# A change to a kernel

A Trainium2 kernel in raw Bass. Each change is traced through the code before it is run; then its result is given, and at the end why.

## The inputs

From the reference program:

~~~python
D_MODEL = 1024
BATCH = 1
SEQ = 1024
DEPTH = 2
GRID_W = 64
CTX_LEN = 256
HEAD_DIM = 64
BRANCH_W = D_MODEL // 2
MIX_W = 2 * BRANCH_W
NA_HEADS = BRANCH_W // HEAD_DIM
NA_WIN_ROWS = 8
NA_WIN_COLS = 16
GQA_HEADS = BRANCH_W // HEAD_DIM
GQA_KV_HEADS = 2
GQA_GROUP = GQA_HEADS // GQA_KV_HEADS
GQA_KV_W = GQA_KV_HEADS * HEAD_DIM
ROPE_THETA = 10000.0
ROPE_FREQS = HEAD_DIM // 4
Q_BLOCK = 128
RWKV_HEADS = BRANCH_W // HEAD_DIM
DECAY_LORA = 32
ICLR_LORA = 32
HY_WIDTH = BRANCH_W
HY_ORDER = 2
HY_POS_BANDS = 16
HY_POS_DIM = 1 + 2 * HY_POS_BANDS
HY_FILTER_HIDDEN = 64
HY_DECAY_TARGET = 1e-2
HY_FAST_DECAY_PCT = 0.3
HY_SLOW_DECAY_PCT = 1.5
NORM_EPS = 1e-6
RWKV_GN_EPS = 64e-5
N_ATTN_LAYERS = (DEPTH + 1) // 2
N_REC_LAYERS = DEPTH // 2
ATTN_SPLITS = (BRANCH_W, BRANCH_W, BRANCH_W, BRANCH_W, BRANCH_W, GQA_KV_W, GQA_KV_W, BRANCH_W)
ATTN_IN = 6 * BRANCH_W + 2 * GQA_KV_W
RWKV_SHIFT_W = 3 * BRANCH_W + 2 * DECAY_LORA + 2 * ICLR_LORA
DEPTH_2 = 1
CHUNK = 128
def setup_inputs(seed=0):
    out = dict(first_inputs(seed))
    for name, value in second_inputs(seed + 1).items():
        if name != "x":
            out[name + "_2"] = value
    return out
def setup_inputs(seed=0):
    import zlib
    import numpy as np
    out = dict(_drawn_inputs(seed))
    spreads = {}
    factors = {'gqa_q_gain': 6.051,
     'gqa_k_gain': 5.809,
     'rwkv_w_up': 3.58,
     'rwkv_gn_w': 4.69,
     'rwkv_gn_b': 3.771}
    for name, (base, spread) in spreads.items():
        noise = np.random.default_rng([zlib.crc32(name.encode()), seed]).standard_normal(out[name].shape)
        drawn = base * np.exp(spread * noise) if base else spread * noise
        out[name] = jnp.asarray(drawn.astype(out[name].dtype))
    for name, factor in factors.items():
        out[name] = (out[name] * factor).astype(out[name].dtype)
    return out
~~~

## The kernel

This version passes the check below. Parts that the changes do not touch are left out, as marked.

~~~python
from contextlib import ExitStack
import numpy as np
import concourse.bass as bass
from concourse import mybir
F32 = mybir.dt.float32
ACT = mybir.ActivationFunctionType
ALU = mybir.AluOpType
AX = mybir.AxisListType
P = 128
D = 1024
KT = D // P
LAT = 1024
CTX = 256
TOK = LAT + CTX
LT = LAT // P
CT = CTX // P
HD = 64
HEADS = 8
HW = HEADS * HD
# ... lines 20 to 31 left out
class Stage:
    def __init__(self, nc, name):
        self.nc, self.name, self.stack, self.sems, self.n = nc, name, ExitStack(), [], 0
    def __enter__(self):
        return self
    def sb(self, name, shape, dt=F32, side="left"):
        return self.stack.enter_context(self.nc.sbuf_tensor(f"{self.name}_{name}", shape, dt, side=side))
    def ps(self, name, shape=(P, 512), dt=F32):
        return self.stack.enter_context(self.nc.psum_tensor(f"{self.name}_{name}", list(shape), dt))
# ... lines 41 to 119 left out
def norm_stage(nc, name, ident, tiles, xT, x_of, y_of=None, gate=None, y_row=None, z_row=None, z_out=None,
               modA=None, modB=None):
# ... lines 122 to 131 left out
        loaded = [st.sem(f"loaded{p}") for p in range(2)]
        row_in = st.sem("row_in")
        z_ready, ss_ready, ms_ready, rt_ready, xn_ready, trans, evac, stored, dve_seq, zz = (st.sem(n) for n in (
            "z_ready", "ss_ready", "ms_ready", "rt_ready", "xn_ready", "trans", "evac", "stored", "dve_seq", "zz"))
# ... lines 136 to 236 left out
        stored = [st.sem(f"stored{r}") for r in range(R)]
# ... lines 238 to 306 left out
        loaded = [st.sem(f"loaded{p}") for p in range(2)]
        gains_in, ss_ready, ms_ready, rt_ready, roped, trans, evac_a, evac_v, stored, dve_seq = (st.sem(n) for n in (
            "gains_in", "ss_ready", "ms_ready", "rt_ready", "roped", "trans", "evac_a", "evac_v", "stored", "dve_seq"))
# ... lines 310 to 392 left out
def attention_stage(nc, name, ident, loops, K, nk, units, loads, NLOAD, kv_shared, o_out, window=None, causal=None):
# ... lines 394 to 420 left out
        loaded = [st.sem(f"loaded{s}") for s in range(2)]
        scored, maxed, probs, trans, turned, summed, normed, stored, dve_seq, bias_ready = (st.sem(n) for n in (
            "scored", "maxed", "probs", "trans", "turned", "summed", "normed", "stored", "dve_seq", "bias_ready"))
# ... lines 424 to 426 left out
            tl = units[x]["tiles"]
# ... lines 428 to 494 left out
                                mm = pe.matmul(po[w % 2][:, 0:HD], probT[w % 2][:, t, :], v[ks][:, u["tiles"][t], :],
                                               start=(t == 0), stop=(t == len(u["tiles"]) - 1))
# ... lines 497 to 566 left out
        zeroed, filled, stored = (st.sem(n) for n in ("zeroed", "filled", "stored"))
# ... lines 568 to 649 left out
        loaded = [st.sem(f"loaded{p}") for p in range(2)]
# ... lines 651 to 690 left out
NF = 9
C = 64
NCH = TOK // C
CCH = CTX // C
# ... lines 695 to 697 left out
        zeroed, stored = st.sem("zeroed"), st.sem("stored")
# ... lines 699 to 708 left out
def rwkv_feature_stage(nc, ap, ident, U2, FE, segments):
    with Stage(nc, "feat") as st:
# ... lines 711 to 746 left out
        for tiles, row0, out0 in segments:
            with nc.Fori(0, tiles) as i:
                with nc.Block() as block:
                    @block.sync
                    def _(sp):
                        for a in range(3):
# ... lines 753 to 761 stand in the diff
                        nc.scalar.activation(lora[:, 0:64], s[:, 1536:1600], ACT.Tanh)
                        nc.scalar.copy(lora[:, 64:128], s[:, 1600:1664]).then_inc(tanh, 1)
                        act.wait_ge(trans, 1)
                        nc.scalar.copy(loraT[:, :], pt[:, 0:P]).then_inc(turned, 1)
                        nc.scalar.copy(f[:, 0, :], s[:, 0:512])
# ... lines 767 to 774 left out
                    def _(pe):
                        pe.wait_ge(tanh, 1)
                        pe.transpose(pt[:, 0:P], lora[:, :], ident[:, :]).then_inc(trans, 1)
                        pe.wait_ge(turned, 1)
# ... lines 779 to 782 left out
                    def _(dve):
# ... lines 784 to 804 left out
                        for d in range(2):
                            dve.tensor_scalar(f[:, 3 + 3 * d, :], z[:, d, :], -float(np.exp(-0.5)), None, ALU.mult)
                            link(dve.tensor_tensor(f[:, 5 + 3 * d, :], f[:, 2, :], z[:, 2 + d, :], ALU.mult))
                            link(dve.scalar_tensor_tensor(out=z[:, 2 + d, :], in0=z[:, 2 + d, :], scalar=-1.0, in1=ka_row[:, :], op0=ALU.add, op1=ALU.mult))
                            link(dve.scalar_tensor_tensor(out=f[:, 4 + 3 * d, :], in0=z[:, 2 + d, :], scalar=1.0, in1=k, op0=ALU.add, op1=ALU.mult))
# ... lines 810 to 844 stand in the diff
                sp.dma_start(tri[:, :, :], ap["tri"]).then_inc(const_in, 16)
                sp.dma_start(lev[:, :, :, :], ap["lev"]).then_inc(const_in, 16)
                sp.dma_start(lev0[:, :, :], ap["lev0"]).then_inc(const_in, 16)
                sp.dma_start(keep[:, :, :, :], ap["keep"]).then_inc(const_in, 16)
                sp.wait_ge(const_in, 64)
            @block.vector
            def _(dve):
# ... lines 852 to 1061 stand in the diff
        lev[:, 0, n] = same & (s // b < t // b)
        lev[:, 1, n] = same & (s // b > t // b)
    lev0 = -np.stack([lev[:, 0, 0].T, lev[:, 1, 0].T], 1)
    return tri, keep, lev, np.ascontiguousarray(lev0)
# ... lines 1066 to 1069 left out
def hyena_conv3_stage(nc, ap, U2, HX):
    W3 = 3 * HW
    with Stage(nc, "conv3") as st:
# ... lines 1073 to 1075 left out
        const_in, stored = st.sem("const_in"), st.sem("stored")
        loaded = [st.sem(f"loaded{p}") for p in range(2)]
        done = [st.sem(f"done{p}") for p in range(2)]
        seq = [st.sem(f"seq{p}") for p in range(2)]
# ... lines 1080 to 1115 left out
def hyena_stage(nc, ap, HX, O):
    with Stage(nc, "hy") as st:
        z = st.sb("z", [P, LT, HW])
        with Stage(nc, "hyp") as sr:
# ... lines 1120 to 1124 left out
            KS = st.sb("KS", [P, 2, 8, HW])
            YS = st.sb("YS", [P, 2, 8, HW])
# ... lines 1127 to 1130 left out
def hyena_filters(nc, ap, HX, z, plus, minus, rk, Kn):
    TWO_PI_HI, TWO_PI_LO = 6.28125, float(2 * np.pi - 6.28125)
    MAGIC = 12582912.0
    with Stage(nc, "hyf") as sf:
# ... lines 1135 to 1145 left out
        ones = sf.sb("ones", [P, P])
# ... lines 1147 to 1151 left out
        small_in, set_, hid_mm, reduced, sine, taps_mm, taps_out, squared, sums, root, seq, z_in, nyq = (sf.sem(n) for n in names)
# ... lines 1153 to 1262 left out
        bank = [ss.ps(f"bank{i}") for i in range(6)]
        f_in = [ss.sem(f"f_in{b}") for b in range(2)]
        k_mm, k_out, z_mm, z_out, seq = (ss.sem(n) for n in ("k_mm", "k_out", "z_mm", "z_out", "seq"))
# ... lines 1266 to 1358 left out
def hyena_inverse(nc, ap, order, HX, YS, z, O):
    with Stage(nc, f"inv{order}") as st:
# ... lines 1361 to 1367 left out
        mm_done, out, stored, seq = (st.sem(n) for n in ("mm_done", "out", "stored", "seq"))
# ... lines 1369 to 1373 left out
        with nc.Fori(0, LT // 2) as m:
            with nc.Block() as block:
# ... lines 1376 to 1393 left out
                def _(dve):
                    link = Linked(dve, seq)
                    for b in range(2):
# ... lines 1397 to 1402 left out
                        dve.tensor_tensor(zt if O is None else tb, tb, x[b][:, :].unsqueeze(1), ALU.mult).then_inc(out, 1)
# ... lines 1404 to 1426 left out
def rwkv_readout_stage(nc, ap, FE, Y, O):
    GN_EPS = 64e-5
    with Stage(nc, "read") as st:
# ... lines 1430 to 1434 left out
        const_in, ms_ready, rt_ready, centred, squared, done, stored = (st.sem(n) for n in (
            "const_in", "ms_ready", "rt_ready", "centred", "squared", "done", "stored"))
        loaded = [st.sem(f"loaded{p}") for p in range(2)]
        bonus_in = [st.sem(f"bonus_in{p}") for p in range(2)]
        seq, pseq = st.sem("seq"), st.sem("pseq")
# ... lines 1440 to 1445 left out
                sp.wait_ge(const_in, 48)
        with nc.Fori(0, LT // 2) as i:
# ... lines 1448 to 1460 stand in the diff
                    sp.wait_ge(stored, 32)
                @block.scalar
# ... lines 1463 to 1468 left out
                def heads(x):
                    return x.rearrange("p (h d) -> p h d", d=HD)
                @block.gpsimd
                def _(pool):
# ... lines 1473 to 1479 stand in the diff
                        link(pool.tensor_scalar(f[p][:, 2, :], f[p][:, 2, :], 0.5, None, ALU.mult))
                @block.vector
# ... lines 1482 to 1488 stand in the diff
                        link(dve.tensor_scalar(m[p][:, 0, :], m[p][:, 0, :], 1.0 / HD, None, ALU.mult))
                        dve.tensor_tensor(heads(yy), heads(yy), m[p][:, 0, :].unsqueeze(2).to_broadcast([P, HEADS, HD]), ALU.subtract).then_inc(centred, 1)
                        dve.wait_ge(pseq, 4 * p + 4)
                        link(dve.tensor_reduce(m[p][:, 2, :], heads(f[p][:, 2, :]), AX.X, ALU.add))
                        link(dve.tensor_tensor(heads(f[p][:, 1, :]), heads(f[p][:, 1, :]), m[p][:, 2, :].unsqueeze(2).to_broadcast([P, HEADS, HD]), ALU.mult))
# ... lines 1494 to 1503 left out
def forget_stage(nc, ap, U3, keep):
    with Stage(nc, "forget") as st:
# ... lines 1506 to 1508 left out
        tri = st.sb("tri", [P, P])
        ones = st.sb("ones", [P, P])
        pc = st.ps("pc")
        loaded, x_ready, exped, lns, lf, mm_done, seq = (st.sem(n) for n in ("loaded", "x_ready", "exped", "lns", "lf", "mm_done", "seq"))
        with nc.Block() as block:
            @block.sync
            def _(sp):
                sp.dma_start(f[:, :, :], U3[:, 2560:2568].rearrange("(n p) h -> p n h", p=P)).then_inc(loaded, 16)
                sp.dma_start(b[:, :], ap["b_forget_2"][0].partition_broadcast(P)).then_inc(loaded, 16)
                sp.dma_start(tri[:, :], ap["tri128"]).then_inc(loaded, 16)
            @block.scalar
            def _(act):
                act.wait_ge(x_ready, 1)
                nc.scalar.activation(g[:, :, :], g[:, :, :], ACT.Exp).then_inc(exped, 1)
# ... lines 1523 to 1525 left out
            def _(dve):
# ... lines 1527 to 1534 left out
                dve.tensor_tensor(f[:, :, :], f[:, :, :], g[:, :, :], ALU.subtract).then_inc(lf, 1)
# ... lines 1536 to 1538 left out
            def _(pe):
                pe.wait_ge(lf, 1)
                pe.wait_ge(loaded, 48)
                pe.wait_ge(seq, 1)
# ... lines 1543 to 1553 left out
        loaded = [st.sem(f"loaded{p}") for p in range(2)]
        filled = [st.sem(f"filled{p}") for p in range(2)]
        trans, evac, stored = (st.sem(n) for n in ("trans", "evac", "stored"))
# ... lines 1557 to 1625 left out
        tri = st.sb("tri", [P, P])
# ... lines 1627 to 1630 left out
        const_in, trans, gelu, centred, squared, ms_ready, rt_ready, v_ready, mixed, done, stored, seq = (st.sem(n) for n in (
            "const_in", "trans", "gelu", "centred", "squared", "ms_ready", "rt_ready", "v_ready", "mixed", "done", "stored", "seq"))
        loaded = [st.sem(f"loaded{p}") for p in range(2)]
# ... lines 1634 to 1707 left out
def merge_stage(nc, ident, O, xT, gain):
    with Stage(nc, "merge") as st:
# ... lines 1710 to 1714 left out
        loaded = [st.sem(f"loaded{p}") for p in range(2)]
        ss_ready, ms_ready, rt_ready, scaled, trans, evac, seq = (st.sem(n) for n in ("ss_ready", "ms_ready", "rt_ready", "scaled", "trans", "evac", "seq"))
        with nc.Fori(0, LT // 2) as i:
            with nc.Block() as block:
# ... lines 1719 to 1749 left out
                def _(pe):
                    for n in range(4):
                        pe.wait_ge(scaled, n + 1)
# ... lines 1753 to 1816 left out
def build(nc, ap, out, scratch, part="ab"):
    U1 = scratch("U1", (TOK, ATTN_IN))
    QT = scratch("QT", (13 * P, TOK))
    REP = scratch("REP", (HEADS, PADR, HD, P))
    O1 = scratch("O1", (TOK, D))
# ... lines 1822 to 1828 stand in the diff
    Y2 = scratch("Y2", (LAT, D))
    H0 = scratch("H0", (LAT, D))
    U3 = scratch("U3", (LAT, BLK_IN))
    QF = scratch("QF", (2 * HEADS, KF, LAT))
    O3 = scratch("O3", (LAT, D))
# ... lines 1834 to 1840 left out
    with Stage(nc, "main") as st:
        ident = st.sb("ident", [P, P])
# ... lines 1843 to 1845 left out
        with nc.Block() as block:
            @block.sync
            def _(sp):
                sp.dma_start(ident[:, :], ap["ident"]).then_inc(const_in, 16)
                for g, (src, lo, hi) in enumerate((("pre_mix_gain_2", 0, 8), ("pre_ffn_gain_2", 0, 8), ("out_norm_a_gain_2", 0, 4), ("out_norm_b_gain_2", 4, 8))):
                    to = {0: 0, 1: 2, 2: 1, 3: 1}[g]
                    sp.dma_start(gains[:, to, lo:hi], cols(ap[src][0]), allow_slow_non_contiguous=True).then_inc(const_in, 16)
# ... lines 1853 to 1911 left out
def constants():
    tri, keep, lev, lev0 = scan_constants()
    feats, window, dft, idft, alt = hyena_constants()
    s, t = np.meshgrid(np.arange(P), np.arange(P), indexing="ij")
    return dict(ident=np.eye(P, dtype=np.float32), rope=rope_table(), window_mask=window_mask(), tri=tri, keep=keep, lev=lev, lev0=lev0,
                hy_feats=feats, hy_window=window, dft=dft, idft=idft, alternate=alt,
                tri128=(s <= t).astype(np.float32),
                causal_mask=np.where(s >= t, 0.0, -1e30).astype(np.float32))
# ... lines 1920 to 1940 left out
~~~

## The check

Each version is built for the chip and then run in the instruction-level simulator with its race detector on. The run must end, and the outputs must be finite and agree with the reference within bounds. A version can fail by a data race, a semaphore race, a deadlock, NaN or inf, wrong values, a read of memory that it has not written, or a refusal by the build. The simulator fills memory that was never written with NaN and refuses most reads of bytes that still belong to an earlier tile.

## Change 1, to the kernel above

~~~diff
--- before.py
+++ after.py
@@ -753,9 +753,11 @@
                             src = U2[row0 + a - 1:row0 + a - 1 + tiles * P, 0:RW].rearrange("(n p) d -> n p d", p=P)
                             sp.dma_start(u[a][:, :], src[i]).then_inc(loaded, 16)
                         sp.wait_ge(done, 1)
-                        dst = FE[out0:out0 + tiles * P, :, :].rearrange("(n p) f d -> n p f d", p=P)
-                        sp.dma_start(dst[i], f[:, :, :]).then_inc(stored, 16)
-                        sp.wait_ge(stored, 16)
+                        dst = FE[out0:out0 + tiles * P].rearrange("(n p) b (x d) -> n p b x d", p=P, d=HD)
+                        heads = f[:, :, :].rearrange("p f (a b d) -> p b (f a) d", b=2, d=HD)
+                        for b in range(2):
+                            sp.dma_start(dst[i][:, b], heads[:, b]).then_inc(stored, 16)
+                        sp.wait_ge(stored, 32)
                     @block.scalar
                     def _(act):
                         act.wait_ge(shifted, 1)
@@ -810,35 +812,38 @@
                         dve.sem_inc(done, 1)
                 st.clear()
 def rwkv_scan_stage(nc, ap, ident, FE, Y):
-    W = HEADS * C
+    NP2 = HEADS // 2
+    W = NP2 * P
     LEV = 6
     with Stage(nc, "scan") as st:
-        tri = st.sb("tri", [C, 4, C])
-        lev = st.sb("lev", [C, 2, LEV, C])
-        lev0 = st.sb("lev0", [C, 2, C])
-        keep = st.sb("keep", [C, 2, 2, C])
-        ones = st.sb("ones", [C, 1])
-        S = [st.sb(f"S{d}", [C, W]) for d in range(2)]
-        F = [st.sb(f"F{d}", [C, 6, W]) for d in range(2)]
-        ex = [st.sb(f"ex{d}", [C, 3, W]) for d in range(2)]
-        eT = [st.sb(f"eT{d}", [C, HEADS]) for d in range(2)]
-        q4 = [st.sb(f"q4{d}", [C, 4, W]) for d in range(2)]
-        AR = [st.sb(f"AR{d}", [C, HEADS, 2, C]) for d in range(2)]
-        KB = [st.sb(f"KB{d}", [C, 2, W]) for d in range(2)]
-        GB = [st.sb(f"GB{d}", [C, HEADS, 2, C]) for d in range(2)]
-        GK = [st.sb(f"GK{d}", [C, HEADS, 2, C]) for d in range(2)]
-        X = [st.sb(f"X{d}", [C, LEV, W]) for d in range(2)]
-        T = [st.sb(f"T{d}", [C, W]) for d in range(2)]
-        TT = [st.sb(f"TT{d}", [C, W]) for d in range(2)]
-        Pm = [st.sb(f"Pm{d}", [C, W]) for d in range(2)]
-        Wm = [st.sb(f"Wm{d}", [C, W]) for d in range(2)]
-        Un = [st.sb(f"Un{d}", [C, W]) for d in range(2)]
-        Yo = [st.sb(f"Yo{d}", [C, W]) for d in range(2)]
-        bank = [[st.ps(f"bank{d}{b}", (C, 512)) for b in range(4)] for d in range(2)]
+        tri = st.sb("tri", [P, 4, P])
+        lev = st.sb("lev", [P, 2, LEV, P])
+        lev0 = st.sb("lev0", [P, 2, P])
+        keep = st.sb("keep", [P, 2, 2, P])
+        ones = st.sb("ones", [P, P])
+        S = [st.sb(f"S{d}", [P, W]) for d in range(2)]
+        F = [[st.sb(f"F{d}{c}", [P, 6, NP2, C]) for c in range(2)] for d in range(2)]
+        ex = [st.sb(f"ex{d}", [P, 3, NP2, C]) for d in range(2)]
+        eT = [st.sb(f"eT{d}", [P, W]) for d in range(2)]
+        LW = [st.sb(f"LW{d}", [P, NP2, P]) for d in range(2)]
+        V = [st.sb(f"V{d}", [P, NP2, P]) for d in range(2)]
+        q4 = [st.sb(f"q4{d}", [P, 4, NP2, P]) for d in range(2)]
+        AR = [st.sb(f"AR{d}", [P, NP2, 2, P]) for d in range(2)]
+        KB = [st.sb(f"KB{d}", [P, 2, W]) for d in range(2)]
+        GB = [st.sb(f"GB{d}", [P, NP2, 2, P]) for d in range(2)]
+        GK = [st.sb(f"GK{d}", [P, NP2, 2, P]) for d in range(2)]
+        X = [st.sb(f"X{d}", [P, LEV, W]) for d in range(2)]
+        T = [st.sb(f"T{d}", [P, W]) for d in range(2)]
+        TT = [st.sb(f"TT{d}", [P, W]) for d in range(2)]
+        Pm = [st.sb(f"Pm{d}", [P, W]) for d in range(2)]
+        Wm = [st.sb(f"Wm{d}", [P, W]) for d in range(2)]
+        Un = [st.sb(f"Un{d}", [P, W]) for d in range(2)]
+        Yo = [st.sb(f"Yo{d}", [P, NP2, P]) for d in range(2)]
+        bank = [[st.ps(f"bank{d}{b}") for b in range(4)] for d in range(2)]
         const_in, cleared = st.sem("const_in"), st.sem("cleared")
         e = [{n: st.sem(f"{n}{d}") for n in (
-            "loaded", "sums", "exps", "scaled", "turned", "turned_a", "turned_v", "grams", "masked", "levels", "mb", "t0",
-            "p_mm", "p_out", "dt_mm", "dt_out", "w_mm", "w_out", "u_mm", "u_out", "ys_mm", "y_out", "stored", "seq")} for d in range(2)]
+            "loaded0_", "loaded1_", "blocks", "sums", "exps", "scaled", "turned", "turned_a", "turned_v", "grams", "masked", "levels", "mb", "t0",
+            "p_mm", "p_out", "dt_mm", "dt_out", "w_mm", "w_out", "u_mm", "u_out", "ys_mm", "y_out", "s_out", "stored", "seq")} for d in range(2)]
         with nc.Block() as block:
             @block.sync
             def _(sp):
@@ -852,210 +857,246 @@
                 dve.memset(ones[:, :], 1.0).then_inc(cleared, 1)
                 for d in range(2):
                     dve.memset(S[d][:, :], 0.0).then_inc(cleared, 1)
-                dve.wait_ge(cleared, 3)
+                    dve.memset(LW[d][:, :, :], 0.0).then_inc(cleared, 1)
+                    dve.memset(V[d][:, :, :], 0.0).then_inc(cleared, 1)
+                    dve.memset(q4[d][:, :, :, :], 0.0).then_inc(cleared, 1)
+                dve.wait_ge(cleared, 9)
         st.clear()
-        FEv = FE.rearrange("(n c) f d -> n c f d", c=C)
-        def hc(h):
-            return slice(h * C, (h + 1) * C)
-        def chunk(i, nb, emit):
-            at = (i, nb)
+        FEv = FE.rearrange("(n c) b f -> n c b f", c=C)
+        def hp(h):
+            return slice(h * P, (h + 1) * P)
+        HALF = [slice(0, C), slice(C, P)]
+        def chunks(at, emit):
             with nc.Block() as block:
                 @block.sync
                 def _(sp):
-                    for d in range(2):
-                        sp.dma_start(F[d][:, 0:3, :], FEv[at[d]][:, 0:3, :]).then_inc(e[d]["loaded"], 16)
-                        sp.dma_start(F[d][:, 3:6, :], FEv[at[d]][:, 3 + 3 * d:6 + 3 * d, :]).then_inc(e[d]["loaded"], 16)
+                    for c in range(2):
+                        for d in range(2):
+                            for b in range(2):
+                                sp.dma_start(F[d][c][HALF[b], 0:3, :, :], FEv[at(d, c)][:, b, 0:3 * 256]).then_inc(e[d][f"loaded{c}_"], 16)
+                                sp.dma_start(F[d][c][HALF[b], 3:6, :, :], FEv[at(d, c)][:, b, (3 + 3 * d) * 256:(6 + 3 * d) * 256]).then_inc(e[d][f"loaded{c}_"], 16)
                     if emit:
-                        for d in range(2):
-                            sp.wait_ge(e[d]["y_out"], 1)
-                            yv = Y[d].rearrange("(n c) w -> n c w", c=C)
-                            sp.dma_start(yv[at[d] - CCH], Yo[d][:, :]).then_inc(e[d]["stored"], 16)
-                        for d in range(2):
-                            sp.wait_ge(e[d]["stored"], 16)
+                        for c in range(2):
+                            for d in range(2):
+                                sp.wait_ge(e[d]["y_out"], c + 1)
+                                yv = Y[d].rearrange("(n c) (a b w) -> n b c a w", c=C, b=2, w=HD)
+                                for b in range(2):
+                                    sp.dma_start(yv[at(d, c) - CCH, b], Yo[d][HALF[b], :, HALF[b]]).then_inc(e[d]["stored"], 16)
+                        for d in range(2):
+                            sp.wait_ge(e[d]["stored"], 64)
                 @block.tensor
                 def _(pe):
-                    for d in range(2):
-                        s, b = e[d], bank[d]
-                        pe.wait_ge(s["loaded"], 32)
-                        pe.matmul(b[0][:, :], tri[:, 2 * d, :], F[d][:, 3, :], start=True, stop=True)
-                        pe.matmul(b[1][:, :], tri[:, 2 * d + 1, :], F[d][:, 3, :], start=True, stop=True)
-                        for h in range(HEADS):
-                            mm = pe.matmul(b[2][:, h:h + 1], F[d][:, 3, hc(h)], ones[:, :], start=True, stop=True)
-                        mm.then_inc(s["sums"], 1)
-                    for d in range(2):
-                        s, b = e[d], bank[d]
-                        for x, to in ((0, 3), (1, 0), (2, 1), (3, 2)):
-                            pe.wait_ge(s["scaled"], x + 1)
-                            if x == 1:
-                                pe.wait_ge(s["exps"], 4)
-                            for h in range(HEADS):
-                                mm = pe.transpose(b[to][:, hc(h)], q4[d][:, x, hc(h)], ident[0:C, 0:C])
-                            mm.then_inc(s["turned"], 1)
-                    for d in range(2):
-                        s, b = e[d], bank[d]
-                        pe.wait_ge(s["turned_a"], 2)
-                        pe.wait_ge(s["turned_v"], 2)
-                        for x, base in ((1, 0), (0, 2)):
-                            for h in range(HEADS):
-                                mm = pe.matmul(b[base + h // 4][:, (h % 4) * 2 * C:(h % 4 + 1) * 2 * C], KB[d][:, x, hc(h)],
-                                               AR[d][:, h, :, :].rearrange("p a t -> p (a t)"), start=True, stop=True)
-                            mm.then_inc(s["grams"], 1)
-                    for d in range(2):
-                        s, b = e[d], bank[d]
-                        pe.wait_ge(s["masked"], 1)
-                        for h in range(HEADS):
-                            mm = pe.matmul(b[0][:, hc(h)], AR[d][:, h, 0, :], KB[d][:, 1, hc(h)], start=True, stop=True)
-                        mm.then_inc(s["mb"], 1)
-                    for l in range(1, LEV):
+                    for c in range(2):
+                        for d in range(2):
+                            s, b, f = e[d], bank[d], F[d][c]
+                            pe.wait_ge(s[f"loaded{c}_"], 64)
+                            if c:
+                                pe.wait_ge(s["s_out"], 1)
+                                if emit:
+                                    pe.wait_ge(s["y_out"], 1)
+                            lw = f[:, 3, :, :].rearrange("p a j -> p (a j)")
+                            pe.matmul(b[0][:, 0:256], tri[:, 2 * d, :], lw, start=True, stop=True)
+                            pe.matmul(b[1][:, 0:256], tri[:, 2 * d + 1, :], lw, start=True, stop=True)
+                            pe.wait_ge(s["blocks"], 4 * c + 2)
+                            for h in range(NP2):
+                                mm = pe.matmul(b[2][:, hp(h)], LW[d][:, h, :], ones[:, :], start=True, stop=True)
+                            mm.then_inc(s["sums"], 1)
                         for d in range(2):
                             s, b = e[d], bank[d]
-                            pe.wait_ge(s["levels"], l + 2)
-                            pe.wait_ge(s["t0"], 1)
-                            pe.wait_ge(s["masked"], 4)
-                            if l > 1:
-                                pe.wait_ge(s["dt_out"], l - 1)
-                            for h in range(HEADS):
-                                mm = pe.matmul(b[1][:, hc(h)], X[d][:, l, hc(h)], T[d][:, hc(h)], start=True, stop=True)
-                            mm.then_inc(s["p_mm"], 1)
+                            for x, to in ((0, 3), (1, 0), (2, 1), (3, 2)):
+                                pe.wait_ge(s["scaled"], 8 * c + 2 * x + 2)
+                                if x == 1:
+                                    pe.wait_ge(s["exps"], 4 * c + 4)
+                                for h in range(NP2):
+                                    mm = pe.transpose(b[to][:, hp(h)], q4[d][:, x, h, :], ident[:, :])
+                                mm.then_inc(s["turned"], 1)
                         for d in range(2):
                             s, b = e[d], bank[d]
-                            pe.wait_ge(s["p_out"], l)
-                            for h in range(HEADS):
-                                if l < LEV - 1:
-                                    pe.matmul(b[2][:, hc(h)], TT[d][:, hc(h)], Pm[d][:, hc(h)], start=True, stop=True)
-                                mm = pe.matmul(b[3][:, hc(h)], Pm[d][:, hc(h)], TT[d][:, hc(h)], start=True, stop=True)
-                            mm.then_inc(s["dt_mm"], 1)
-                    for d in range(2):
-                        s, b = e[d], bank[d]
-                        for h in range(HEADS):
-                            pe.matmul(b[0][:, hc(h)], AR[d][:, h, 0, :], S[d][:, hc(h)], start=True, stop=False)
-                            mm = pe.matmul(b[0][:, hc(h)], GK[d][:, h, 0, :], F[d][:, 1, hc(h)], start=False, stop=True)
-                        mm.then_inc(s["w_mm"], 1)
-                    for d in range(2):
-                        s, b = e[d], bank[d]
-                        pe.wait_ge(s["w_out"], 1)
-                        pe.wait_ge(s["dt_out"], LEV - 1)
-                        for h in range(HEADS):
-                            mm = pe.matmul(b[1][:, hc(h)], TT[d][:, hc(h)], Wm[d][:, hc(h)], start=True, stop=True)
-                        mm.then_inc(s["u_mm"], 1)
-                    for d in range(2):
-                        s, b = e[d], bank[d]
-                        pe.wait_ge(s["u_out"], 1)
-                        if emit:
-                            for h in range(HEADS):
-                                pe.matmul(b[2][:, hc(h)], AR[d][:, h, 1, :], S[d][:, hc(h)], start=True, stop=False)
-                                pe.matmul(b[2][:, hc(h)], GK[d][:, h, 1, :], F[d][:, 1, hc(h)], start=False, stop=False)
-                                mm = pe.matmul(b[2][:, hc(h)], GB[d][:, h, 1, :], Un[d][:, hc(h)], start=False, stop=True)
-                        for h in range(HEADS):
-                            pe.matmul(b[3][:, hc(h)], ident[0:C, 0:C], S[d][:, hc(h)], start=True, stop=False)
-                            pe.matmul(b[3][:, hc(h)], q4[d][:, 2, hc(h)], F[d][:, 1, hc(h)], start=False, stop=False)
-                            mm = pe.matmul(b[3][:, hc(h)], q4[d][:, 3, hc(h)], Un[d][:, hc(h)], start=False, stop=True)
-                        mm.then_inc(s["ys_mm"], 1)
+                            pe.wait_ge(s["turned_a"], 2 * c + 2)
+                            pe.wait_ge(s["turned_v"], 2 * c + 2)
+                            for x, base in ((1, 0), (0, 2)):
+                                for h in range(NP2):
+                                    mm = pe.matmul(b[base + h // 2][:, (h % 2) * 2 * P:(h % 2 + 1) * 2 * P], KB[d][:, x, hp(h)],
+                                                   AR[d][:, h, :, :].rearrange("p a t -> p (a t)"), start=True, stop=True)
+                                mm.then_inc(s["grams"], 1)
+                        for d in range(2):
+                            s, b = e[d], bank[d]
+                            pe.wait_ge(s["masked"], 4 * c + 1)
+                            for h in range(NP2):
+                                mm = pe.matmul(b[0][:, hp(h)], AR[d][:, h, 0, :], KB[d][:, 1, hp(h)], start=True, stop=True)
+                            mm.then_inc(s["mb"], 1)
+                        for l in range(1, LEV):
+                            for d in range(2):
+                                s, b = e[d], bank[d]
+                                pe.wait_ge(s["levels"], 7 * c + l + 2)
+                                pe.wait_ge(s["t0"], c + 1)
+                                pe.wait_ge(s["masked"], 4 * c + 4)
+                                if l > 1:
+                                    pe.wait_ge(s["dt_out"], 5 * c + l - 1)
+                                for h in range(NP2):
+                                    mm = pe.matmul(b[1][:, hp(h)], X[d][:, l, hp(h)], T[d][:, hp(h)], start=True, stop=True)
+                                mm.then_inc(s["p_mm"], 1)
+                            for d in range(2):
+                                s, b = e[d], bank[d]
+                                pe.wait_ge(s["p_out"], 5 * c + l)
+                                for h in range(NP2):
+                                    if l < LEV - 1:
+                                        pe.matmul(b[2][:, hp(h)], TT[d][:, hp(h)], Pm[d][:, hp(h)], start=True, stop=True)
+                                    mm = pe.matmul(b[3][:, hp(h)], Pm[d][:, hp(h)], TT[d][:, hp(h)], start=True, stop=True)
+                                mm.then_inc(s["dt_mm"], 1)
+                        for d in range(2):
+                            s, b = e[d], bank[d]
+                            pe.wait_ge(s["blocks"], 4 * c + 4)
+                            for h in range(NP2):
+                                pe.matmul(b[0][:, hp(h)], AR[d][:, h, 0, :], S[d][:, hp(h)], start=True, stop=False)
+                                mm = pe.matmul(b[0][:, hp(h)], GK[d][:, h, 0, :], V[d][:, h, :], start=False, stop=True)
+                            mm.then_inc(s["w_mm"], 1)
+                        for d in range(2):
+                            s, b = e[d], bank[d]
+                            pe.wait_ge(s["w_out"], c + 1)
+                            pe.wait_ge(s["dt_out"], 5 * c + LEV - 1)
+                            for h in range(NP2):
+                                mm = pe.matmul(b[1][:, hp(h)], TT[d][:, hp(h)], Wm[d][:, hp(h)], start=True, stop=True)
+                            mm.then_inc(s["u_mm"], 1)
+                        for d in range(2):
+                            s, b = e[d], bank[d]
+                            pe.wait_ge(s["u_out"], c + 1)
+                            if emit:
+                                for h in range(NP2):
+                                    pe.matmul(b[2][:, hp(h)], AR[d][:, h, 1, :], S[d][:, hp(h)], start=True, stop=False)
+                                    pe.matmul(b[2][:, hp(h)], GK[d][:, h, 1, :], V[d][:, h, :], start=False, stop=False)
+                                    mm = pe.matmul(b[2][:, hp(h)], GB[d][:, h, 1, :], Un[d][:, hp(h)], start=False, stop=True)
+                            for h in range(NP2):
+                                pe.matmul(b[3][:, hp(h)], ident[:, :], S[d][:, hp(h)], start=True, stop=False)
+                                pe.matmul(b[3][:, hp(h)], q4[d][:, 2, h, :], V[d][:, h, :], start=False, stop=False)
+                                mm = pe.matmul(b[3][:, hp(h)], q4[d][:, 3, h, :], Un[d][:, hp(h)], start=False, stop=True)
+                            mm.then_inc(s["ys_mm"], 1)
                 @block.scalar
                 def _(act):
-                    for d in range(2):
-                        s, b = e[d], bank[d]
-                        act.wait_ge(s["sums"], 1)
-                        nc.scalar.activation(ex[d][:, 0, :], b[1][:, :], ACT.Exp).then_inc(s["exps"], 1)
-                        nc.scalar.activation(ex[d][:, 1, :], b[0][:, :], ACT.Exp).then_inc(s["exps"], 1)
-                        nc.scalar.activation(ex[d][:, 2, :], b[0][:, :], ACT.Exp, scale=-1.0).then_inc(s["exps"], 1)
-                        nc.scalar.activation(eT[d][:, :], b[2][:, 0:HEADS], ACT.Exp).then_inc(s["exps"], 1)
-                    for d in range(2):
-                        s, b = e[d], bank[d]
-                        for x, of in ((0, 3), (1, 0)):
-                            act.wait_ge(s["turned"], x + 1)
-                            nc.scalar.copy(AR[d][:, :, x, :], b[of][:, :].rearrange("p (h t) -> p h t", t=C)).then_inc(s["turned_a"], 1)
-                    for l in range(1, LEV):
+                    for c in range(2):
                         for d in range(2):
                             s, b = e[d], bank[d]
-                            act.wait_ge(s["p_mm"], l)
-                            if l > 1:
-                                act.wait_ge(s["dt_mm"], l - 1)
-                            nc.scalar.copy(Pm[d][:, :], b[1][:, :]).then_inc(s["p_out"], 1)
-                    for d in range(2):
-                        s, b = e[d], bank[d]
-                        act.wait_ge(s["w_mm"], 1)
-                        nc.scalar.copy(Wm[d][:, :], b[0][:, :]).then_inc(s["w_out"], 1)
-                    if emit:
+                            act.wait_ge(s["sums"], c + 1)
+                            flat = [ex[d][:, x, :, :].rearrange("p a j -> p (a j)") for x in range(3)]
+                            nc.scalar.activation(flat[0], b[1][:, 0:256], ACT.Exp).then_inc(s["exps"], 1)
+                            nc.scalar.activation(flat[1], b[0][:, 0:256], ACT.Exp).then_inc(s["exps"], 1)
+                            nc.scalar.activation(flat[2], b[0][:, 0:256], ACT.Exp, scale=-1.0).then_inc(s["exps"], 1)
+                            nc.scalar.activation(eT[d][:, :], b[2][:, :], ACT.Exp).then_inc(s["exps"], 1)
                         for d in range(2):
                             s, b = e[d], bank[d]
-                            act.wait_ge(s["ys_mm"], 1)
-                            nc.scalar.copy(Yo[d][:, :], b[2][:, :]).then_inc(s["y_out"], 1)
+                            for x, of in ((0, 3), (1, 0)):
+                                act.wait_ge(s["turned"], 4 * c + x + 1)
+                                nc.scalar.copy(AR[d][:, :, x, :], b[of][:, :].rearrange("p (h t) -> p h t", t=P)).then_inc(s["turned_a"], 1)
+                        for l in range(1, LEV):
+                            for d in range(2):
+                                s, b = e[d], bank[d]
+                                act.wait_ge(s["p_mm"], 5 * c + l)
+                                if l > 1:
+                                    act.wait_ge(s["dt_mm"], 5 * c + l - 1)
+                                nc.scalar.copy(Pm[d][:, :], b[1][:, :]).then_inc(s["p_out"], 1)
+                        for d in range(2):
+                            s, b = e[d], bank[d]
+                            act.wait_ge(s["w_mm"], c + 1)
+                            nc.scalar.copy(Wm[d][:, :], b[0][:, :]).then_inc(s["w_out"], 1)
+                        if emit:
+                            for d in range(2):
+                                s, b = e[d], bank[d]
+                                act.wait_ge(s["ys_mm"], c + 1)
+                                if c:
+                                    act.wait_ge(s["stored"], 32)
+                                nc.scalar.copy(Yo[d][:, :, :].rearrange("p a w -> p (a w)"), b[2][:, :]).then_inc(s["y_out"], 1)
                 @block.gpsimd
                 def _(pool):
-                    for d in range(2):
-                        s = e[d]
-                        pool.wait_ge(s["masked"], 2)
-                        for l in range(LEV):
-                            pool.tensor_tensor(X[d][:, l, :].rearrange("p (h t) -> p h t", t=C), GB[d][:, :, 0, :],
-                                               lev[:, d, l:l + 1, :].to_broadcast([C, HEADS, C]), ALU.mult).then_inc(s["levels"], 1)
-                            if l == 0:
-                                pool.wait_ge(s["levels"], 1)
-                                pool.tensor_tensor(TT[d][:, :].rearrange("p (h t) -> p h t", t=C),
-                                                   ident[0:C, 0:C].unsqueeze(1).to_broadcast([C, HEADS, C]),
-                                                   X[d][:, 0, :].rearrange("p (h t) -> p h t", t=C), ALU.subtract).then_inc(s["levels"], 1)
+                    for c in range(2):
+                        for d in range(2):
+                            s = e[d]
+                            pool.wait_ge(s[f"loaded{c}_"], 64)
+                            if c:
+                                pool.wait_ge(s["ys_mm"], 1)
+                                for own in e:
+                                    pool.wait_ge(own["levels"], 7)
+                            for fld, to in ((3, LW), (1, V)):
+                                for b in range(2):
+                                    pool.tensor_copy(to[d][HALF[b], :, HALF[b]], F[d][c][HALF[b], fld, :, :]).then_inc(s["blocks"], 1)
+                        for d in range(2):
+                            s = e[d]
+                            for own in e:
+                                pool.wait_ge(own["blocks"], 4 * c + 4)
+                            pool.wait_ge(s["masked"], 4 * c + 2)
+                            for l in range(LEV):
+                                pool.tensor_tensor(X[d][:, l, :].rearrange("p (h t) -> p h t", t=P), GB[d][:, :, 0, :],
+                                                   lev[:, d, l:l + 1, :].to_broadcast([P, NP2, P]), ALU.mult).then_inc(s["levels"], 1)
+                                if l == 0:
+                                    pool.wait_ge(s["levels"], 7 * c + 1)
+                                    pool.tensor_tensor(TT[d][:, :].rearrange("p (h t) -> p h t", t=P),
+                                                       ident[:, :].unsqueeze(1).to_broadcast([P, NP2, P]),
+                                                       X[d][:, 0, :].rearrange("p (h t) -> p h t", t=P), ALU.subtract).then_inc(s["levels"], 1)
                 @block.vector
                 def _(dve):
                     link = Linked(dve, e[0]["seq"])
-                    for d in range(2):
-                        s = e[d]
-                        dve.wait_ge(s["loaded"], 32)
-                        for x, (fld, ee) in enumerate(((2, 0), (0, 1), (4, 2), (5, 2))):
-                            dve.wait_ge(s["exps"], ee + 1)
-                            dve.tensor_tensor(q4[d][:, x, :], F[d][:, fld, :], ex[d][:, ee, :], ALU.mult).then_inc(s["scaled"], 1)
-                    for d in range(2):
-                        s, b = e[d], bank[d]
-                        for x, of in ((0, 1), (1, 2)):
-                            dve.wait_ge(s["turned"], x + 3)
-                            dve.tensor_copy(KB[d][:, x, :], b[of][:, :]).then_inc(s["turned_v"], 1)
-                    for d in range(2):
-                        s, b = e[d], bank[d]
-                        for g, dst in ((0, GB), (1, GK)):
-                            dve.wait_ge(s["grams"], g + 1)
-                            for hh in range(2):
-                                dve.tensor_tensor(dst[d][:, 4 * hh:4 * hh + 4, :, :].rearrange("p h a t -> p h (a t)"),
-                                                  b[2 * g + hh][:, :].rearrange("p (h x) -> p h x", x=2 * C),
-                                                  keep[:, d, :, :].rearrange("p a t -> p (a t)").unsqueeze(1).to_broadcast([C, 4, 2 * C]),
-                                                  ALU.mult).then_inc(s["masked"], 1)
-                    for d in range(2):
-                        s, b = e[d], bank[d]
-                        dve.wait_ge(s["mb"], 1)
-                        link(dve.tensor_tensor(T[d][:, :].rearrange("p (h t) -> p h t", t=C), b[0][:, :].rearrange("p (h t) -> p h t", t=C),
-                                               lev0[:, d:d + 1, :].to_broadcast([C, HEADS, C]), ALU.mult))
-                        dve.tensor_tensor(T[d][:, :].rearrange("p (h t) -> p h t", t=C), T[d][:, :].rearrange("p (h t) -> p h t", t=C),
-                                          ident[0:C, 0:C].unsqueeze(1).to_broadcast([C, HEADS, C]), ALU.add).then_inc(s["t0"], 1)
-                    for l in range(1, LEV):
+                    for c in range(2):
+                        for d in range(2):
+                            s = e[d]
+                            dve.wait_ge(s[f"loaded{c}_"], 64)
+                            if c:
+                                dve.wait_ge(s["ys_mm"], 1)
+                            for x, (fld, ee) in enumerate(((2, 0), (0, 1), (4, 2), (5, 2))):
+                                dve.wait_ge(s["exps"], 4 * c + ee + 1)
+                                for b in range(2):
+                                    dve.tensor_tensor(q4[d][HALF[b], x, :, HALF[b]], F[d][c][HALF[b], fld, :, :], ex[d][HALF[b], ee, :, :], ALU.mult).then_inc(s["scaled"], 1)
                         for d in range(2):
                             s, b = e[d], bank[d]
-                            dve.wait_ge(s["dt_mm"], l)
-                            if l == 1:
-                                dve.wait_ge(s["t0"], 1)
-                                dve.wait_ge(s["levels"], 2)
-                            if l < LEV - 1:
-                                dve.tensor_tensor(T[d][:, :], T[d][:, :], b[2][:, :], ALU.subtract)
-                            dve.tensor_tensor(TT[d][:, :], TT[d][:, :], b[3][:, :], ALU.subtract).then_inc(s["dt_out"], 1)
-                            dve.wait_ge(s["dt_out"], l)
-                    for d in range(2):
-                        s, b = e[d], bank[d]
-                        dve.wait_ge(s["u_mm"], 1)
-                        dve.tensor_scalar(Un[d][:, :], b[1][:, :], -1.0, None, ALU.mult).then_inc(s["u_out"], 1)
-                    for d in range(2):
-                        s, b = e[d], bank[d]
-                        dve.wait_ge(s["ys_mm"], 1)
-                        link(dve.tensor_tensor(S[d][:, :].rearrange("p (h t) -> p h t", t=C), b[3][:, :].rearrange("p (h t) -> p h t", t=C),
-                                               eT[d][:, :].unsqueeze(2).to_broadcast([C, HEADS, C]), ALU.mult))
-        with nc.Fori(0, CCH) as i:
-            chunk(i, i * -1 + (CCH - 1), False)
+                            for x, of in ((0, 1), (1, 2)):
+                                dve.wait_ge(s["turned"], 4 * c + x + 3)
+                                dve.tensor_copy(KB[d][:, x, :], b[of][:, :]).then_inc(s["turned_v"], 1)
+                        for d in range(2):
+                            s, b = e[d], bank[d]
+                            for g, dst in ((0, GB), (1, GK)):
+                                dve.wait_ge(s["grams"], 2 * c + g + 1)
+                                for hh in range(2):
+                                    dve.tensor_tensor(dst[d][:, 2 * hh:2 * hh + 2, :, :].rearrange("p h a t -> p h (a t)"),
+                                                      b[2 * g + hh][:, :].rearrange("p (h x) -> p h x", x=2 * P),
+                                                      keep[:, d, :, :].rearrange("p a t -> p (a t)").unsqueeze(1).to_broadcast([P, 2, 2 * P]),
+                                                      ALU.mult).then_inc(s["masked"], 1)
+                        for d in range(2):
+                            s, b = e[d], bank[d]
+                            dve.wait_ge(s["mb"], c + 1)
+                            link(dve.tensor_tensor(T[d][:, :].rearrange("p (h t) -> p h t", t=P), b[0][:, :].rearrange("p (h t) -> p h t", t=P),
+                                                   lev0[:, d:d + 1, :].to_broadcast([P, NP2, P]), ALU.mult))
+                            dve.tensor_tensor(T[d][:, :].rearrange("p (h t) -> p h t", t=P), T[d][:, :].rearrange("p (h t) -> p h t", t=P),
+                                              ident[:, :].unsqueeze(1).to_broadcast([P, NP2, P]), ALU.add).then_inc(s["t0"], 1)
+                        for l in range(1, LEV):
+                            for d in range(2):
+                                s, b = e[d], bank[d]
+                                dve.wait_ge(s["dt_mm"], 5 * c + l)
+                                if l == 1:
+                                    dve.wait_ge(s["t0"], c + 1)
+                                    dve.wait_ge(s["levels"], 7 * c + 2)
+                                if l < LEV - 1:
+                                    dve.tensor_tensor(T[d][:, :], T[d][:, :], b[2][:, :], ALU.subtract)
+                                dve.tensor_tensor(TT[d][:, :], TT[d][:, :], b[3][:, :], ALU.subtract).then_inc(s["dt_out"], 1)
+                                dve.wait_ge(s["dt_out"], 5 * c + l)
+                        for d in range(2):
+                            s, b = e[d], bank[d]
+                            dve.wait_ge(s["u_mm"], c + 1)
+                            dve.tensor_scalar(Un[d][:, :], b[1][:, :], -1.0, None, ALU.mult).then_inc(s["u_out"], 1)
+                        for d in range(2):
+                            s, b = e[d], bank[d]
+                            dve.wait_ge(s["ys_mm"], c + 1)
+                            dve.tensor_tensor(S[d][:, :], b[3][:, :], eT[d][:, :], ALU.mult).then_inc(s["s_out"], 1)
+        with nc.Fori(0, CCH // 2) as i:
+            chunks(lambda d, c: i * 2 + c if d == 0 else i * -2 + (CCH - 1 - c), False)
             st.clear()
-        with nc.Fori(CCH, NCH) as i:
-            chunk(i, i * -1 + (NCH - 1 + CCH), True)
+        with nc.Fori(CCH // 2, NCH // 2) as i:
+            chunks(lambda d, c: i * 2 + c if d == 0 else i * -2 + (NCH - 1 + CCH - c), True)
             st.clear()
 def scan_constants():
-    s, t = np.meshgrid(np.arange(C), np.arange(C), indexing="ij")
+    s, t = np.meshgrid(np.arange(P), np.arange(P), indexing="ij")
     f = np.float32
-    tri = np.stack([s <= t, s < t, s >= t, s > t], 1).astype(f)
-    keep = np.stack([np.stack([s < t, s <= t], 1), np.stack([s > t, s >= t], 1)], 1).astype(f)
-    lev = np.zeros((C, 2, 6, C), f)
+    own = s // C == t // C
+    tri = np.stack([own & (s <= t), own & (s < t), own & (s >= t), own & (s > t)], 1).astype(f)
+    keep = np.stack([np.stack([own & (s < t), own & (s <= t)], 1), np.stack([own & (s > t), own & (s >= t)], 1)], 1).astype(f)
+    lev = np.zeros((P, 2, 6, P), f)
     for n in range(6):
         b = 1 << n
         same = (s // (2 * b)) == (t // (2 * b))
@@ -1448,13 +1489,13 @@
             with nc.Block() as block:
                 @block.sync
                 def _(sp):
-                    fe = FE[CTX:TOK].rearrange("(n q p) f d -> n q p f d", q=2, p=P)
+                    fe = FE[CTX:TOK].rearrange("(n q p) b (f a d) -> n q b f p a d", q=2, p=P, a=4, d=HD)
                     for p in range(2):
                         for d in range(2):
                             sp.dma_start(y[p][:, d, :], rows(Y[d], True)[i, p]).then_inc(loaded[p], 16)
-                        sp.dma_start(f[p][:, 0:2, :], fe[i, p][:, 0:2, :]).then_inc(loaded[p], 16)
-                        sp.dma_start(f[p][:, 2, :], fe[i, p][:, 4, :]).then_inc(loaded[p], 16)
-                        sp.dma_start(f[p][:, 3, :], fe[i, p][:, 7, :]).then_inc(loaded[p], 16)
+                        for to, of in enumerate((0, 1, 4, 7)):
+                            for b in range(2):
+                                sp.dma_start(f[p][:, to, :].rearrange("p (a b d) -> p b a d", b=2, d=HD)[:, b], fe[i, p][b, of]).then_inc(loaded[p], 16)
                     for p in range(2):
                         sp.wait_ge(done, p + 1)
                         sp.dma_start(rows(O[0:LAT, 0:HW], True)[i, p], y[p][:, 0, :]).then_inc(stored, 16)
@@ -1473,7 +1514,7 @@
                     for p in range(2):
                         link = Linked(pool, pseq)
                         link.n = 4 * p
-                        pool.wait_ge(loaded[p], 80)
+                        pool.wait_ge(loaded[p], 160)
                         link(pool.tensor_tensor(f[p][:, 2, :], f[p][:, 2, :], f[p][:, 3, :], ALU.add))
                         link(pool.tensor_tensor(f[p][:, 2, :], f[p][:, 2, :], f[p][:, 0, :], ALU.mult))
                         link(pool.tensor_tensor(f[p][:, 2, :], f[p][:, 2, :], cst[:, 2, :], ALU.mult))
@@ -1482,7 +1523,7 @@
                 def _(dve):
                     link = Linked(dve, seq)
                     for p in range(2):
-                        dve.wait_ge(loaded[p], 80)
+                        dve.wait_ge(loaded[p], 160)
                         yy = y[p][:, 0, :]
                         link(dve.tensor_tensor(yy, yy, y[p][:, 1, :], ALU.add))
                         link(dve.tensor_reduce(m[p][:, 0, :], heads(yy), AX.X, ALU.add))
@@ -1822,7 +1863,7 @@
     Y1 = scratch("Y1", (TOK, D))
     X1 = scratch("X1", (LAT, D))
     U2 = scratch("U2", (U2_ROWS, REC_IN))
-    FE = scratch("FE", (TOK, NF, HW))
+    FE = scratch("FE", (TOK, 2, NF * HW // 2))
     YS = [scratch(f"YS{d}", (LAT, HW)) for d in range(2)]
     HX = scratch("HX", (3, LAT, HW))
     O2 = scratch("O2", (LAT, D))
~~~

### Trace

1. The hunks in order.
 - Feature store: `FE` is written by two DMAs per tile, `stored` goes to 32.
 - Scan buffers: 128-partition tiles, two heads per block; new `LW`, `V`, `s_out`, `blocks`, `loaded0_`, `loaded1_`; `F[d][c]`.
 - Init: memsets, `cleared` to 9.
 - Scan body: `chunks(at, emit)` runs two chunks per Block on 8 banks; thresholds are scaled by `c`.
 - `scan_constants`: 128×128 block-diagonal masks.
 - Readout: 8 `f` loads per `p`, threshold 160.
 - `FE` scratch: (TOK, 2, 2304).

2. Feature store. `f` is [128, 9, 512]; column a·128+b·64+d is head 2a+b. In `heads`, the step of `f` is 512 = 4·128, so `(f a)` merges to 36 steps of 128. `heads[:, b]` is [128,36,64] and `dst[i][:, b]` is [128,36,64]. Both wait for `done`; 2·16 = 32. Column f·256+a·64+d of half b holds field f, head 2a+b. Closed.

3. Scan loads. `F[d][c][HALF[b], 0:3, :, :]` is [64,3,4,64] and takes `FEv[...][:, b, 0:768]`, 768 elements per token in the same order. Fields 3..5 take (3+3d)·256 to (6+3d)·256; for d=1 that ends at 2304, the edge. Does the builder take a 4-D destination against a 2-D source with equal counts? The Trainium skill does not say, and no printed line tests it. It stays a small risk. Four DMAs per (c,d) give 64, on a semaphore of their own, so a wait for 64 is a full count.

4. Chunk indices. CCH=4, NCH=20. Context i=0: d0 takes 0,1 and d1 takes 3,2; i=1: 2,3 and 1,0. Latent i=2: 4,5 and 19,18; i=5: 10,11 and 13,12; i=9: 18,19 and 5,4. Minus CCH, Y indices stay in 0..15.

5. Space in bytes per partition: constants 11776, S 4096, F 24576, ex 6144, eT/LW/V 12288, q4 16384, AR/KB/GB/GK 32768, X 24576, the six W tiles 24576. Sum 157184, against about 208 KiB (212992). The main stage adds `ident` (512), `gains` and what else lines left out give it; an `xT` of 1280 tokens by 8 fp32 would be 40960, still inside. PSUM stays at 8 banks of 2 KiB. Semaphores: 27·2+2 = 56.

6. First matmuls. `tri` is block-diagonal because of `own`, so the two heads on partitions 0..63 and 64..127 do not mix. `b[2]` gets LW^T·ones, the per-row sum over its own half only if the off-diagonal part of `LW` is zero: memset before, and only the diagonal blocks are written. `blocks` 4c+2 covers the two LW copies (order LW b0, LW b1, V b0, V b1); `blocks` 4c+4 comes before V is read. `q4` also keeps zero off-diagonals, so the full transpose reads written bytes.

7. Bank reuse inside a chunk.
 - x=0 goes to b3; x=1 goes to b0 only after `exps` 4c+4, when b0, b1, b2 have been read. x=2, 3 go to b1, b2 after that.
 - Grams wait for `turned_a` 2c+2 and `turned_v` 2c+2, so all four banks are drained; 256 columns per pair, two pairs per bank, 512 columns.
 - `mb` writes b0 after `masked` 4c+1, which was the b0 read.
 - Level matmuls wait for `masked` 4c+4 and `t0` c+1; b1 is rewritten after `p_out`, b2 and b3 after `dt_out` 5c+l-1.
 - The w group in b0 follows `t0`; the groups in b2 and b3 follow `dt_out` 5c+5.
 Each head's accumulation group closes before the next `start=True` in that bank, so the cleared bits (the PSUM page: a bank by quadrants) harm no open group.

8. Level counts. Pool: X0 =7c+1, TT =7c+2, X1 =7c+3 ... X5 =7c+7. PE at l=1 waits 7c+3, at l=3 waits 7c+5, at l=5 waits 7c+7. `scaled` is 8 per chunk, PE waits 8c+2,4,6,8. `exps` 4, `turned` 4, `grams` 2, `masked` 4, `dt_mm` 5: all thresholds agree.

9. The turn from c=0 to c=1. Which tiles still have readers?
 - b0 and b1: `w_out` and `u_out` were waited by PE. b2: `y_out` 1 if `emit`, else the last DVE read is inside `dt_out` 5. b3: `s_out` 1.
 - `q4`: DVE waits `ys_mm` 1, after PE's last read. `LW`, `V`: Pool waits `ys_mm` 1.
 - `ex`, `eT`: ACT waits `sums` 2, which PE gives after `s_out` 1 and, earlier, `scaled` 8.
 - AR, KB: rewritten after `turned` 5..8, behind the PE reads; matmuls complete in program order by the tensor-engine page.
 - GB: Pool's reads end at `levels` 7, waited by PE before `grams` 3. X, TT, T, Pm, Wm, Un: their rewriting waits sit behind c=1 PE work.
 - S: PE reads it in c=1 after `s_out` 1.
 - Yo: ACT waits `stored` 32. The c=1 stores need `y_out` 2, which ACT gives after that wait, so 32 can only be both c=0 DMAs. The final wait is 64.

10. Deadlock? SP's c=0 stores need `y_out` 1, from ACT after `ys_mm` 1. PE in c=1 needs `s_out` 1 and `y_out` 1, neither needing c=1 work. Pool's `levels` 7 and `blocks` waits are on its own past instructions. No cycle.

11. Does the end of the Block leave anything in flight? `S` used `link(...)`; now it is `.then_inc(s["s_out"], 1)`. The 1 of c=0 is waited for by PE. In c=1 nothing waits for `s_out` 2, and `st.clear()` follows. Every other last count is waited: `blocks` 8, `levels` 14, `stored` 64, `y_out` 2. If the Block's end does not drain VectorE, the clear is unordered with this write. What `clear` emits is in lines left out, and no printed line shows what the end of a Block emits, so no fault can be rested on it.

12. Values. Masked products stay block-diagonal: `keep` carries `own`, and `lev` uses 2b ≤ 64. w is AR^T·S + GK^T·V, with S diagonal from zero; `eT` row (b,j) repeats exp of the sum across 128 columns, matching the old scaling. Yo's diagonal blocks go to `(a b w)`, head 2a+b. Correct order.

13. Operand rules. The half-wise `q4` multiply starts output, `F` and `ex` on the same partition (0 or 64), so two SBUF inputs share a quadrant. The S multiply has one PSUM input. Pool touches SBUF only. Moving operands are 128 or 256 columns.

14. Init: 1 + 2·4 = 9. Readout: 2 + 8 = 10 DMAs, 160; `fe[i, p][b, of]` is [128,4,64], same as its destination, and fields 0, 1, 4, 7 are as before.

15. Weighing. No printed line gives a failure. The riskiest new access is the rewriting of b3 and `eT` at c=1, closed by `pe.wait_ge(s["s_out"], 1)`. Two risks remain: the unwaited `s_out` 2 before `st.clear()` (a semaphore race if the Block does not drain) and the unequal DMA shapes (a refusal). A pass is forecast.

Verdict before the run: it passes the check (chance of passing: 73 in 100).

### Result

The version passed the check.

## Why change 1 passed

A near version failed with a semaphore race:

~~~text
SemaphoreRace: SP (I-6868) increments semaphore 153:scan_loaded0 from 64 to 80 and is not ordered after DVE (I-7683)'s wait for it >= 64, which can be met by SP (I-6822) (incremented it to 16), SP (I-6827) (incremented it to 32), SP (I-6832) (incremented it to 48), SP (I-6837) (incremented it to 64) and also by SP (I-6827) (incremented it to 32), SP (I-6832) (incremented it to 48), SP (I-6837) (incremented it to 64) and this update: on hardware the wait may pass after either.
~~~

From that version to this one (the hunks that bear on the fault; one other is left out):

~~~diff
--- before.py
+++ after.py
@@ -843,5 +843,5 @@
         const_in, cleared = st.sem("const_in"), st.sem("cleared")
         e = [{n: st.sem(f"{n}{d}") for n in (
-            "loaded", "blocks", "sums", "exps", "scaled", "turned", "turned_a", "turned_v", "grams", "masked", "levels", "mb", "t0",
+            "loaded0_", "loaded1_", "blocks", "sums", "exps", "scaled", "turned", "turned_a", "turned_v", "grams", "masked", "levels", "mb", "t0",
             "p_mm", "p_out", "dt_mm", "dt_out", "w_mm", "w_out", "u_mm", "u_out", "ys_mm", "y_out", "s_out", "stored", "seq")} for d in range(2)]
         with nc.Block() as block:
@@ -874,6 +874,6 @@
                         for d in range(2):
                             for b in range(2):
-                                sp.dma_start(F[d][c][HALF[b], 0:3, :, :], FEv[at(d, c)][:, b, 0:3 * 256]).then_inc(e[d]["loaded"], 16)
-                                sp.dma_start(F[d][c][HALF[b], 3:6, :, :], FEv[at(d, c)][:, b, (3 + 3 * d) * 256:(6 + 3 * d) * 256]).then_inc(e[d]["loaded"], 16)
+                                sp.dma_start(F[d][c][HALF[b], 0:3, :, :], FEv[at(d, c)][:, b, 0:3 * 256]).then_inc(e[d][f"loaded{c}_"], 16)
+                                sp.dma_start(F[d][c][HALF[b], 3:6, :, :], FEv[at(d, c)][:, b, (3 + 3 * d) * 256:(6 + 3 * d) * 256]).then_inc(e[d][f"loaded{c}_"], 16)
                     if emit:
                         for c in range(2):
@@ -890,5 +890,5 @@
                         for d in range(2):
                             s, b, f = e[d], bank[d], F[d][c]
-                            pe.wait_ge(s["loaded"], 64 * (c + 1))
+                            pe.wait_ge(s[f"loaded{c}_"], 64)
                             if c:
                                 pe.wait_ge(s["s_out"], 1)
@@ -1011,7 +1011,9 @@
                         for d in range(2):
                             s = e[d]
-                            pool.wait_ge(s["loaded"], 64 * (c + 1))
+                            pool.wait_ge(s[f"loaded{c}_"], 64)
                             if c:
                                 pool.wait_ge(s["ys_mm"], 1)
+                                for own in e:
+                                    pool.wait_ge(own["levels"], 7)
                             for fld, to in ((3, LW), (1, V)):
                                 for b in range(2):
@@ -1034,5 +1038,5 @@
                         for d in range(2):
                             s = e[d]
-                            dve.wait_ge(s["loaded"], 64 * (c + 1))
+                            dve.wait_ge(s[f"loaded{c}_"], 64)
                             if c:
                                 dve.wait_ge(s["ys_mm"], 1)
~~~

The easiest break is in the input loads. SP issues all sixteen load DMAs of a Block back to back. For each `d`, four belong to `c` = 0 and four to `c` = 1, and no wait stands between them.

The line that keeps this right is `.then_inc(e[d][f"loaded{c}_"], 16)`, with `wait_ge(s[f"loaded{c}_"], 64)` on PE, Pool and DVE. Four increments of 16 make 64, so 64 is the full count of one chunk.

The near version put both chunks on `loaded` and waited for `64 * (c + 1)`. I-6868 takes `scan_loaded0` from 64 to 80, so it is the first `c` = 1 load. The message says DVE's wait for 64 can be met with I-6868 counted in place of I-6822. DVE could then read `F[0][0]` before a `c` = 0 load has landed. The DMA page gives the same rule: two DMAs in flight on one semaphore can fill each other's count.

Before the change a Block held one chunk. Its two DMAs per direction ended at the awaited 32, and nothing later in the Block raised that semaphore.

The near diff also adds a Pool wait on `levels`. One hunk of it is left out; by the line numbers it adds two lines in the Pool part, which may be the `blocks` wait. The message names neither semaphore, and what the absence of these waits alone would do is not run.

On a chip. No chip run of this version is shown, and a pass in the simulator leaves that open.

The trace in hindsight. The forecast was right. Step 3 decided it: four DMAs per (c,d) "on a semaphore of their own, so a wait for 64 is a full count". Step 15 ranks the rewriting of b3 and `eT` as riskiest, while the near run failed on the loads.

The pass settles for the checker that the unequal DMA shapes of step 3 build, and that the unwaited `s_out` 2 of step 11 raises no report. Step 11 left open what the Block's end emits, which no printed line shows, and what `clear` emits, which is in lines left out. Step 5 guessed an `xT` in place of what the left-out lines of the main stage hold. Step 10 notes that Pool's `levels` and `blocks` waits make no cycle, but no step says what they order.

To carry over. To check, when a change puts two chunks' loads in flight in one block and a wait counts one chunk's loads alone: that each chunk's DMAs raise their own semaphore, or that the later chunk's increments are ordered after the wait or after the increments it counts, so that the awaited count can only be met by that chunk's loads.
